# A change to a kernel

A Trainium2 kernel in raw Bass. Each change is traced through the code before it is run; then its result is given, and at the end why.

## The inputs

From the reference program:

~~~python
D_MODEL = 1024
BATCH = 1
SEQ = 1024
DEPTH = 1
N_META = 16
RWKV_HEADS = 8
HEAD_SIZE = 64
RWKV_WIDTH = RWKV_HEADS * HEAD_SIZE
CONV_GROUPS = 8
CONV_WIDTH = D_MODEL // 2
CONV_K = 3
DECAY_LORA = 64
AAA_LORA = 64
GATE_LORA = 128
N_EXPERTS = 32
TOP_K = 4
D_FF = D_MODEL
SWIGLU_ALPHA = 1.702
SWIGLU_LIMIT = 7.0
MOE_BLOCK = 128
NORM_EPS = 1e-5
LNX_EPS = 64e-5
IN_COLS = 3 * RWKV_WIDTH + 3 * CONV_WIDTH + 2 * D_MODEL
kernel_name = "hybrid_rwkv7_shortconv_moe_block"
_drawn_inputs = setup_inputs
def setup_inputs(seed: int = 0) -> dict:
    key = jax.random.key(seed)
    ks = iter(jax.random.split(key, 48))
    f32 = jnp.float32
    R, C, D = RWKV_WIDTH, CONV_WIDTH, D_MODEL
    def nrm(shape, scale):
        return scale * jax.random.normal(next(ks), shape, f32)
    def uni(shape):
        return jax.random.uniform(next(ks), shape, f32, 0.2, 0.8)
    n = jnp.arange(R, dtype=f32) / (R - 1)
    w0_base = (-6.5 + 5.0 * n ** 0.85)[None, :]
    return {
        "x": nrm((BATCH, SEQ, D), 1.0),
        "meta_tokens": nrm((N_META, D), 1.0),
        "ln1_g": 1.0 + nrm((DEPTH, D), 0.01),
        "w_in": nrm((DEPTH, D, IN_COLS), D ** -0.5),
        "mu_r": uni((DEPTH, R)),
        "mu_k": uni((DEPTH, R)),
        "mu_v": uni((DEPTH, R)),
        "mu_w": uni((DEPTH, D)),
        "mu_a": uni((DEPTH, D)),
        "mu_g": uni((DEPTH, D)),
        "w0": w0_base + nrm((DEPTH, R), 0.1),
        "w_w1": nrm((DEPTH, D, DECAY_LORA), D ** -0.5),
        "w_w2": nrm((DEPTH, DECAY_LORA, R), 0.1 * DECAY_LORA ** -0.5),
        "a0": nrm((DEPTH, R), 0.1),
        "w_a1": nrm((DEPTH, D, AAA_LORA), D ** -0.5),
        "w_a2": nrm((DEPTH, AAA_LORA, R), AAA_LORA ** -0.5),
        "w_g1": nrm((DEPTH, D, GATE_LORA), D ** -0.5),
        "w_g2": nrm((DEPTH, GATE_LORA, R), GATE_LORA ** -0.5),
        "k_k": 0.85 + nrm((DEPTH, R), 0.05),
        "k_a": 1.0 + nrm((DEPTH, R), 0.05),
        "r_k": nrm((DEPTH, R), 0.1),
        "lnx_g": 1.0 + nrm((DEPTH, R), 0.01),
        "lnx_b": nrm((DEPTH, R), 0.01),
        "w_o_rwkv": nrm((DEPTH, R, D), R ** -0.5),
        "conv_w": nrm((DEPTH, CONV_K, C), CONV_K ** -0.5),
        "w_o_conv": nrm((DEPTH, C, D), C ** -0.5),
        "w_o": nrm((DEPTH, D, D), D ** -0.5),
        "ln2_g": 1.0 + nrm((DEPTH, D), 0.01),
        "w_router": nrm((DEPTH, D, N_EXPERTS), D ** -0.5),
        "b_router": nrm((DEPTH, N_EXPERTS), 0.01),
        "w_e_gate": nrm((DEPTH, N_EXPERTS, D, D_FF), D ** -0.5),
        "b_e_gate": nrm((DEPTH, N_EXPERTS, D_FF), 0.01),
        "w_e_up": nrm((DEPTH, N_EXPERTS, D, D_FF), D ** -0.5),
        "b_e_up": nrm((DEPTH, N_EXPERTS, D_FF), 0.01),
        "w_e_down": nrm((DEPTH, N_EXPERTS, D_FF, D), D_FF ** -0.5),
        "b_e_down": nrm((DEPTH, N_EXPERTS, D), 0.01),
        "lnf_g": 1.0 + nrm((D,), 0.01),
    }
def setup_inputs(seed=0):
    import zlib
    import numpy as np
    out = dict(_drawn_inputs(seed))
    spreads = {}
    factors = {'mu_w': 8.0,
     'w_w1': 6.143,
     'w_w2': 4.264,
     'lnx_g': 13.944,
     'lnx_b': 13.353,
     'b_e_gate': 23.103,
     'b_e_up': 29.151,
     'b_e_down': 53.166,
     'lnf_g': 154.469,
     'ln2_g': 3.18,
     'b_router': 2.936}
    for name, (base, spread) in spreads.items():
        noise = np.random.default_rng([zlib.crc32(name.encode()), seed]).standard_normal(out[name].shape)
        drawn = base * np.exp(spread * noise) if base else spread * noise
        out[name] = jnp.asarray(drawn.astype(out[name].dtype))
    for name, factor in factors.items():
        out[name] = (out[name] * factor).astype(out[name].dtype)
    return out
~~~

## The kernel

This version passes the check below. Parts that the changes do not touch are left out, as marked.

~~~python
from contextlib import ExitStack
import concourse.bass as bass
from concourse import mybir
class Plan:
    def __init__(self, nc, at):
        self.nc, self.at = nc, at
    def __call__(self, name, shape, dt=mybir.dt.float32):
        size = 4
        for n in shape[1:]:
            size *= n
        t = self.nc.alloc_sbuf_tensor_at(name, shape, dt, offset=self.at)
        self.at += (size + 31) // 32 * 32
        return t[(slice(None),) * len(shape)]
def mixing_program(nc, ctx, a, bank, keep, shared):
    f32 = mybir.dt.float32
    f32r = mybir.dt.float32r
    u32 = mybir.dt.uint32
    ALU = mybir.AluOpType
    ACT = mybir.ActivationFunctionType
    AX = mybir.AxisListType
    D = 1024
    META = 16
    TOK = 1040
    NT = 10
    TP = TOK // NT
    KT = D // 128
    RW = 512
    NJ = RW // 128
    HS = 64
    NCH = 4
    CH = TOK // NCH
    NU = 2 * NT
    NB = NU // 4
    LEVELS = 7
    EPS = 1e-5
    LNX_EPS = 64e-5
    DECAY = 0.6065306597126334
    def sem(name):
        return ctx.enter_context(nc.semaphore(name))
# ... lines 40 to 43 left out
    START = shared['start']
    wk = Plan(nc, START)
    AT = wk("AT", [TP, NU, 4, TP])
# ... lines 47 to 52 left out
    X = wk("X", [TP, NU, 128])
# ... lines 54 to 56 left out
    S = wk("S", [128, NT + 1, HS])
    U = wk("U", [TP, NU, HS])
# ... lines 59 to 131 left out
    shared.update(mT=mT, wo_t=wo_t, after_wo=wk.at + 4 * KT * D)
    VEC = {}
# ... lines 134 to 139 left out
    JV = {name: i for i, name in enumerate(('mu_r', 'mu_k', 'mu_v', 'w0', 'a0', 'k_k', 'k_a', 'r_k', 'lnx_g', 'lnx_b'))}
    def pj(name):
        return vj[:, JV[name]:JV[name] + 1]
    TA = 'bkav'
    PE_J = ([('z', c) for c in range(NCH)] + [('p', 'r', 0), ('p', 'r', 1)] + [('n', c) for c in range(NCH)]
# ... lines 145 to 157 left out
    ACT_J = ([('p', 'k', c) for c in range(NCH)] + [(x, c) for c in range(NCH) for x in 'za'] + ['sq', ('p', 'r', 0), ('p', 'r', 1)]
# ... lines 159 to 162 left out
    DVE_J = (['k_d', 'k', 'kkr'] + [('cs', c) for c in range(NT)]
# ... lines 164 to 174 left out
    POOL_J = ['vj', 'w2', 'wg2', 'T0', 'R0']
    class Order:
        def __init__(self, sem, labels):
            self.sem, self.labels, self.next = sem, {x: i for i, x in enumerate(labels)}, 0
            assert len(self.labels) == len(labels)
        def done(self, eng, label, j, passed=None):
            eng.wait_ge(self.sem, j * len(self.labels) + self.labels[label] + 1)
            if passed is not None:
                eng.sem_inc(passed, 1)
        def mark(self, ins, label):
            assert self.labels[label] == self.next, label
            self.next = (self.next + 1) % len(self.labels)
            ins.then_inc(self.sem, 1)
# ... lines 188 to 232 left out
    def cols(w, c0, n=128):
        return w[:, bass.ds(c0, n)].rearrange("(k p) c -> p k c", p=128)
    def x_tile(t):
        if t == 0:
            return [((0, META), a['meta_tokens']), ((META, TP), a['x'][0:TP - META, :])]
        return [((0, TP), a['x'][TP * t - META:TP * (t + 1) - META, :])]
# ... lines 239 to 257 left out
        def load(i, c0):
            sp.dma_start(ring[:, i, :, :], cols(w_in, c0)).then_inc(ring_in[i], 16)
# ... lines 260 to 278 left out
        def load_gate(d, into, arrived, i):
            if i < 2:
                sp.dma_start(into[:, i, :, :], cols(w_in, d * 128 + 6 * RW + D * i)).then_inc(arrived[i], 16)
            else:
                sp.dma_start(into[:, 2, 0:4, :], cols(a['w_o_rwkv'], d * 128)).then_inc(arrived[2], 16)
                sp.dma_start(into[:, 2, 4:8, :], cols(a['w_o_conv'], d * 128)).then_inc(arrived[2], 16)
        def load_gates(d, into, arrived):
            for i in range(3):
                load_gate(d, into, arrived, i)
# ... lines 288 to 307 left out
        def step(ins):
            n[0] += 1
            ins.then_inc(pool_c, 1)
            pool.wait_ge(pool_c, n[0])
        def select(out, op, base, pattern, cm, fill):
            step(nc.gpsimd.affine_select(out=out, in_=out, compare_op=op, fill=fill, base=base, pattern=pattern,
                                         channel_multiplier=cm))
# ... lines 315 to 346 left out
    def evac_groups():
        return ((0, 4), (4, 8), (8, 10))
    def on_scalar(act):
        for t in range(NT):
# ... lines 351 to 358 left out
            if t == 1:
                act.wait_ge(vec_ps, 1)
                nc.scalar.activation(vec[:, :], bank[7][:, 0:84], ACT.Copy).then_inc(vec_done, 1)
        for m in range(2):
            for c in range(NCH):
                act.wait_ge(lora_ps, 4 * m + c + 1)
                nc.scalar.activation(o1[:, m, CH * c:CH * (c + 1)], bank[c % 2][:, 0:CH], ACT.Copy).then_inc(lora_ev, 1)
                nc.scalar.activation(o2[:, m, 1 + CH * c:1 + CH * (c + 1)], bank[2 + c % 2][:, 0:CH], ACT.Copy).then_inc(lora_ev, 1)
        act.wait_ge(lora_mix, 4)
        nc.scalar.activation(lw[0:64, :], o1[0:64, 0, :], ACT.Tanh).then_inc(lora_done, 1)
        nc.scalar.activation(lw[64:128, :], o1[64:128, 0, :], ACT.Copy).then_inc(lora_done, 1)
        nc.scalar.activation(lg[:, :], o1[:, 1, :], ACT.Sigmoid).then_inc(lora_done, 1)
        with act.Fori(0, NJ) as j:
            act.wait_ge(col_free, j + 1)
            pool_j.done(act, 'vj', j)
            def project_out(x, c, bk):
                act_j.mark(nc.scalar.activation(pb[:, 'rkv'.index(x), 2 + CH * c:2 + CH * (c + 1)], bank[bk][:, 0:CH], ACT.Copy),
                           ('p', x, c))
# ... lines 377 to 438 left out
        def tokens_hi(c):
            nc.scalar.activation(xm_hi[:, :, CH * c:CH * (c + 1)], xnT[:, :, CH * c:CH * (c + 1)], ACT.Copy
                                 ).then_inc(xm_hi_done, 1)
        def weights_hi(i, arrived):
            act.wait_ge(ring_in[i], arrived)
            nc.scalar.activation(ring_hi[:, i, :, :], ring[:, i, :, :], ACT.Copy).then_inc(ring_hi_done, 1)
        def weights2_hi(i, arrived):
            act.wait_ge(ring2_in[i], arrived)
            nc.scalar.activation(ring2_hi[i][:, :, :], ring2[:, i, :, :], ACT.Copy).then_inc(ring2_hi_done, 1)
        act.wait_ge(col_free, NJ + 1)
        tokens_hi(0)
# ... lines 450 to 481 left out
        def xnT_copy(t):
            dve.wait_ge(xnT_ps, t + 1)
            for h in range(2):
                nc.vector.tensor_tensor(xnT[:, 4 * h:4 * h + 4, TP * t:TP * (t + 1)],
                                        bank[2 * (t % 2) + h][:, 0:4 * TP].rearrange("p (k t) -> p k t", k=4),
                                        vec[:, VEC['ln1_g'] + 4 * h:VEC['ln1_g'] + 4 * h + 4].unsqueeze(2).to_broadcast(
                                            [128, 4, TP]), ALU.mult).then_inc(xnT_done, 1)
# ... lines 489 to 519 left out
        def tt(label, out, a_, b_, op):
            dve_j.mark(nc.vector.tensor_tensor(out, a_, b_, op), label)
        def stt(label, out, in0, s, in1, op0, op1):
            dve_j.mark(nc.vector.scalar_tensor_tensor(out=out, in0=in0, scalar=s, in1=in1, op0=op0, op1=op1), label)
        def chunks(x):
            return x.rearrange("p (c t) -> p c t", t=TP)
# ... lines 526 to 528 left out
            def shift_mix(x, dst):
                i = 'rkv'.index(x)
                act_j.done(dve, ('p', x, NCH - 1), j)
                tt(x + '_d', dst[:, :], pb[:, i, 1:TOK + 1], pb[:, i, 2:TOK + 2], ALU.subtract)
                dve_j.done(dve, x + '_d', j)
                stt(x, dst[:, :], dst[:, :], pj('mu_' + x), pb[:, i, 2:TOK + 2], ALU.mult, ALU.add)
# ... lines 535 to 608 left out
            dve_j.mark(nc.vector.tensor_copy(S[:, 1, :], np_[:, 0, :]), ('S', 0))
# ... lines 610 to 642 left out
        def tokens_lo(c):
            dve.wait_ge(xm_hi_done, c + 1)
            t = slice(CH * c, CH * (c + 1))
            nc.vector.tensor_tensor(xm_lo[:, :, t], xnT[:, :, t], xm_hi[:, :, t].bitcast(f32), ALU.subtract
                                    ).then_inc(xm_lo_done, 1)
        def weights_lo(i, n):
            dve.wait_ge(ring_hi_done, n)
            nc.vector.tensor_tensor(ring_lo[:, i, :, :], ring[:, i, :, :], ring_hi[:, i, :, :].bitcast(f32), ALU.subtract
                                    ).then_inc(ring_lo_done, 1)
        def weights2_lo(i, n):
            dve.wait_ge(ring2_hi_done, n)
            nc.vector.tensor_tensor(ring2_lo[:, i, :, :], ring2[:, i, :, :], ring2_hi[i][:, :, :].bitcast(f32), ALU.subtract
                                    ).then_inc(ring2_lo_done, 1)
# ... lines 656 to 701 left out
    def on_tensor(pe):
# ... lines 703 to 715 left out
        for m in range(2):
            for c in range(NCH):
# ... lines 718 to 723 left out
                ins.then_inc(lora_ps, 1)
        def mm(ps, lhsT, rhs, start=True, stop=True):
            return nc.tensor.matmul(ps, lhsT, rhs, start=start, stop=stop)
        def hp(h):
            return slice(HS * h, HS * (h + 1))
        def tp(c):
            return slice(TP * c, TP * (c + 1))
        def project_keys():
            for c in range(NCH):
                for k in range(KT):
                    ins = mm(bank[2 + c][:, 0:CH], ring[:, 1, k, :], xnT[:, k, CH * c:CH * (c + 1)], k == 0, k == KT - 1)
                ins.then_inc(k_ps, 1)
# ... lines 736 to 889 left out
        def three(ps, w_hi, w_lo, t, start, stop):
            mm(ps, w_hi, xm_hi[:, t[0], t[1]], start, False)
            mm(ps, w_hi, xm_lo[:, t[0], t[1]], False, False)
            return mm(ps, w_lo, xm_hi[:, t[0], t[1]], False, stop)
# ... lines 894 to 935 left out
def experts_program(nc, ctx, a, bank, shared, out):
# ... lines 937 to 939 left out
    ALU = mybir.AluOpType
    ACT = mybir.ActivationFunctionType
    AX = mybir.AxisListType
    D = 1024
    META = 16
    TOK = 1040
    NT = 10
    TP = TOK // NT
    KT = D // 128
    E = 32
    TOPK = 4
    LIMIT = 7.0
    ALPHA = 1.702
    EPS = 1e-5
    ROWS = 128
    OV = 32
    WIDE = ROWS + OV
    MAXR = shared['rounds']
    MAXB = shared['blocks']
    HK, HC = 4, 512
    NPIECE = 12
    NRING = 4
    NRAW = 6
    LEAD = 3
    NGOT = 5
# ... lines 965 to 968 left out
    def sem(name):
        return ctx.enter_context(nc.semaphore(name))
    gate_ps, up_ps, y_ps, ov_ps, tx_ps, ta_ps = bank[0], bank[1], bank[2:4], bank[4:6], bank[6], bank[7]
# ... lines 972 to 1004 left out
    before = rt("before", [TP, NT + 1, E])
# ... lines 1006 to 1034 left out
    def raw_piece(j):
        s = j % NRAW
        return raw_first[:, s, :, :] if s < 4 else raw_rest[:, s - 4, :, :]
# ... lines 1038 to 1043 left out
    x_ov = ex("x_ov", [128, KT, OV])
# ... lines 1045 to 1052 left out
    a_ov = ex("a_ov", [128, KT, OV])
    y_rows = ex("y_rows", [ROWS, D])
    yo_rows = ex("yo_rows", [128, 2, 128])
# ... lines 1056 to 1088 left out
    bias_lo_done = sem("bias_lo_done")
    bias_out = sem("bias_out")
    kind_done = sem("kind_done")
    def sems(name, n):
        return [sem(f"{name}{i}") for i in range(n)]
    raw_in = sems("raw_in", NRAW)
    hi_done = sem("hi_done")
    lo_done = sem("lo_done")
    piece_used = sem("piece_used")
    bias_got = sem("bias_got")
    gu_read = sems("gu_read", 2)
    sig_done = sems("sig_done", 2)
    glu_mid = sems("glu_mid", 2)
    glu_done = sems("glu_done", 2)
    aT_ps = sems("aT_ps", 2)
    ahi_done = sem("ahi_done")
    alo_done = sem("alo_done")
    aov_done = sem("aov_done")
    y_read = sems("y_read", 2)
    pe_passed = sem("pe_passed_e")
    idx_in = sems("idx_in", 2)
# ... lines 1110 to 1126 left out
    X_WIDE = (7, 8, 9, 10)
    LAST_COUNTS = (TOK - 1) // ROWS
    def x_bank(f, wide):
        return ov_ps[0] if f == 1 and not wide else tx_ps
    def piece_of(j):
        if j < 8:
            return (w_gate, w_up)[j // 2 % 2], j % 2, j // 4
        return w_down, (j - 8) // 2, j % 2
    def on_sync(sp):
# ... lines 1136 to 1148 left out
                sp.dma_start(bias_rows_d[:, :, 1, :], bias_lo.bitcast(f32)).then_inc(bias_out, 16)
        sp.wait_ge(table_done, 1)
        n_wide = sp.value_load(starts[0:1, MAXR + 1:MAXR + 2], min_val=1, max_val=E)
        rounds = sp.value_load(table[0:1, MAXR + 1:MAXR + 2], min_val=2, max_val=MAXR - 1)
        sp.wait_ge(hn_out[0], 16 * (NT // 2))
        sp.wait_ge(hn_out[1], 16 * (NT // 2))
        sp.wait_ge(bias_out, 32)
        def load(e_reg, n, j, wide):
            if wide:
                sp.wait_ge(piece_used, n + 1 - NRAW + NRING)
            else:
                sp.wait_ge(lo_done, n + 1 - NRAW + NRING)
            sp.sem_inc(sp_passed, 1)
            load_now(e_reg, j)
        def load_now(e_reg, j):
            w, kh, ch = piece_of(j)
            sp.dma_start(raw_piece(j).rearrange("p k c -> p (k c)"),
                         w[bass.ds(e_reg, 1), kh, ch, :, :].rearrange("a p c -> (a p) c")).then_inc(raw_in[j % NRAW], 16)
        e0 = sp.value_load(table[0:1, 0:1], min_val=0, max_val=E - 1)
        sp.wait_ge(lo_done, NRING)
        for j in range(NRAW):
            load_now(e0, j)
        for first, last, wide in ((0, n_wide, True), (n_wide, rounds, False)):
            with sp.Fori(first, last) as r:
                e = sp.value_load(table[0:1, bass.ds(r, 1)], min_val=0, max_val=E - 1)
                e_next = sp.value_load(table[0:1, bass.ds(r + 1, 1)], min_val=0, max_val=E - 1)
                for j in range(NRAW, NPIECE + NRAW):
                    load(e if j < NPIECE else e_next, r * NPIECE + j, j % NPIECE, wide)
        sp.wait_ge(piece_used, rounds * NPIECE + NRING)
        sp.sem_inc(sp_passed, 1)
        sp.dma_start(gf_b, lnf_g.partition_broadcast(TP)).then_inc(gf_in, 16)
        for t in range(NT):
            sp.wait_ge(fin_done, t + 1)
            if t == 0:
                sp.dma_start(out[0:TP - META, :], fin[META:TP, 0, :]).then_inc(out_done[0], 16)
            else:
                sp.dma_start(out[TP * t - META:TP * (t + 1) - META, :], fin[:, t % 2, :]).then_inc(out_done[t % 2], 16)
        sp.wait_ge(out_done[0], 16 * (NT // 2))
        sp.wait_ge(out_done[1], 16 * (NT // 2))
    def on_gpsimd(pool):
# ... lines 1189 to 1194 left out
        nc.gpsimd.iota(iota_e, pattern=[[1, E]], base=0, channel_multiplier=0,
                       allow_small_or_imprecise_dtypes=True).then_inc(pool_const, 1)
        nc.gpsimd.iota(iota_q, pattern=[[1, MAXR + 1]], base=0, channel_multiplier=0,
                       allow_small_or_imprecise_dtypes=True).then_inc(pool_const, 1)
        nc.gpsimd.memset(kind_f, 1.0).then_inc(pool_const, 1)
        pool.wait_ge(pool_const, 6)
# ... lines 1201 to 1224 left out
        def gather(r, wide):
            start = pool.value_load(starts[0:1, bass.ds(r, 1)], min_val=0, max_val=(MAXB - 2) * ROWS)
            pool.dma_start(idx_t[:, 0:1], rowtok_d[bass.ds(start, ROWS), :]).then_inc(idx_in[0], 16)
            if wide:
                pool.dma_start(idx_t[0:OV, 1:2], rowtok_d[bass.ds(start + ROWS, OV), :]).then_inc(idx_in[1], 16)
            pool.wait_ge(idx_in[0], r * 16 + 16)
            pool.sem_inc(pool_passed, 1)
            nc.gpsimd.indirect_dma_start(out=x_rows, out_offset=None, in_=hn_d,
                                         in_offset=bass.IndirectOffsetOnAxis(ap=idx_t[:, 0:1], axis=0)).then_inc(rows_in[0], 16)
            if wide:
                pool.wait_ge(idx_in[1], r * 16 + 16)
                pool.sem_inc(pool_passed, 1)
                nc.gpsimd.indirect_dma_start(out=xo_rows[0:OV, :], out_offset=None, in_=hn_d,
                                             in_offset=bass.IndirectOffsetOnAxis(ap=idx_t[0:OV, 1:2], axis=0)
                                             ).then_inc(rows_in[1], 16)
        def get_biases(r):
            e = pool.value_load(table[0:1, bass.ds(r, 1)], min_val=0, max_val=E - 1)
            pool.dma_start(bias_t[0:6, :], bias_d[bass.ds(e, 1), :, :].rearrange("a n c -> (a n) c")).then_inc(bias_got, 16)
        gather(0, True)
        get_biases(0)
        for first, last, wide in ((0, n_wide, True), (n_wide, rounds, False)):
            with pool.Fori(first, last) as r:
                pool.wait_ge(rows_in[0], r * 16 + 16)
                if wide:
                    pool.wait_ge(rows_in[1], r * 16 + 16)
                pool.wait_ge(xT_ps[3 if wide else 1], r + 1)
                gather(r + 1, wide)
                pool.wait_ge(piece_used, r * NPIECE + 10 + NRING)
                pool.sem_inc(pool_passed, 1)
                get_biases(r + 1)
        pool.wait_ge(y_out[0], rounds * 16 + 16)
        pool.wait_ge(y_out[1], n_wide * 64 + 64)
        pool.wait_ge(bias_got, rounds * 16 + 16)
        pool.wait_ge(lo_done, rounds * NPIECE + NRING + LEAD)
        for s in range(LEAD, NRAW):
            pool.wait_ge(raw_in[s], rounds * 16 * (NPIECE // NRAW) + 16)
        pool.wait_ge(hi_done, rounds * NPIECE + NRING)
        pool.sem_inc(pool_passed, 1)
        for t in range(NT):
# ... lines 1264 to 1270 left out
    def on_scalar(act):
        for t in range(NT + 1):
            if t == 3:
                act.wait_ge(bias_in, 48)
                nc.scalar.activation(bias_hi, bias_rows, ACT.Copy).then_inc(bias_hi_done, 1)
                act.wait_ge(pool_const, 8)
                nc.scalar.activation(kind_row, kind_f, ACT.Copy).then_inc(kind_done, 1)
                nc.scalar.activation(kind_ov, kind_f[:, :, 0:OV], ACT.Copy).then_inc(kind_done, 1)
            if t >= 1:
                u = t - 1
# ... lines 1281 to 1283 left out
                for h in range(2):
                    nc.scalar.activation(hnT[:, u % 2, 4 * h:4 * h + 4, :],
                                         bank[4 + h][:, 0:4 * TP].rearrange("p (k t) -> p k t", k=4),
                                         ACT.Copy).then_inc(hnT_done, 1)
            if t < NT:
                act.wait_ge(wo_add, 2 * (t + 1))
# ... lines 1290 to 1300 left out
        def split_hi(n, use, j):
            act.wait_ge(raw_in[j % NRAW], use)
            act.wait_ge(piece_used, n + 1)
            nc.scalar.activation(w_hi[:, j % NRING, :, :], raw_piece(j), ACT.Copy).then_inc(hi_done, 1)
        def x_hi_part(r, f, wide):
            act.wait_ge(xT_ps[f], r + 1)
            tx = x_bank(f, wide)[:, :].rearrange("p (k s) -> p k s", k=4)
            if f < 2:
                nc.scalar.activation(x_hi[:, 4 * f:4 * f + 4, :], tx, ACT.Copy).then_inc(xhi_done[f], 1)
            else:
                nc.scalar.activation(x_ov[:, 4 * (f - 2):4 * (f - 2) + 4, :], tx[:, :, 0:OV], ACT.Copy).then_inc(xov_done[f - 2], 1)
        def a_hi_part(r, h):
            act.wait_ge(aT_ps[0], r * 2 + h + 2)
            nc.scalar.activation(a_hi[:, 4 * h:4 * h + 4, :], ta_ps[:, :].rearrange("p (k s) -> p k s", k=4),
                                 ACT.Copy).then_inc(ahi_done, 1)
        def a_ov_part(r, h):
            act.wait_ge(aT_ps[1], r * 2 + h + 2)
            nc.scalar.activation(a_ov[:, 4 * h:4 * h + 4, :], ta_ps[:, 0:128].rearrange("p (c s) -> p c s", c=4),
                                 ACT.Copy).then_inc(aov_done, 1)
        for j in range(NRING):
            split_hi(j, 16, j)
        for f in range(4):
            x_hi_part(0, f, True)
        for first, last, wide in ((0, n_wide, True), (n_wide, rounds, False)):
            with act.Fori(first, last) as r:
                for j in range(NPIECE):
                    jn = j + NRING
                    if j == 8:
                        a_hi_part(r, 1)
                        if wide:
                            x_hi_part(r + 1, 1, wide)
                    split_hi(r * NPIECE + jn, r * (16 * NPIECE // NRAW) + 16 * (jn // NRAW) + 16, jn % NPIECE)
                    if j in (10, 11):
                        n = j - 10
                        if j == 10:
                            act.wait_ge(y_out[0], r * 16 + 16)
                            if wide:
                                act.wait_ge(y_out[1], r * 64 + 64)
                        act.wait_ge(piece_used, r * NPIECE + j + 1 + NRING)
                        nc.scalar.activation(y_rows[:, HC * n:HC * (n + 1)], y_ps[n][:, :], ACT.Copy).then_inc(y_read[0], 1)
                        if wide:
                            nc.scalar.activation(yo_rows[:, n, :], ov_ps[n][:, 0:128], ACT.Copy).then_inc(y_read[1], 1)
                    if j in (1, 5):
                        h = j // 4
                        act.wait_ge(gu_read[0], r * 4 + 2 * h + 3)
                        act.wait_ge(glu_done[0], r * 2 + h + 1)
                        nc.scalar.activation(s_t, g_t, ACT.Sigmoid, scale=ALPHA).then_inc(sig_done[0], 1)
                        if wide:
                            act.wait_ge(gu_read[1], r * 4 + 2 * h + 3)
                            act.wait_ge(glu_done[1], r * 2 + h + 1)
                            nc.scalar.activation(s_ov, g_ov, ACT.Sigmoid, scale=ALPHA).then_inc(sig_done[1], 1)
                    if j == 4 and wide:
                        a_hi_part(r, 0)
                    if j == 5:
                        if wide:
                            a_ov_part(r, 0)
                        else:
                            a_hi_part(r, 0)
                    if j == 7:
                        for f in range(1 if wide else 2):
                            x_hi_part(r + 1, f, wide)
                    if wide:
                        if j == 9:
                            a_ov_part(r, 1)
                        if j in (9, 10):
                            x_hi_part(r + 1, X_WIDE.index(j), wide)
                act.wait_ge(y_read[0], r * 2 + 4)
                start = act.value_load(starts[0:1, bass.ds(r, 1)], min_val=0, max_val=(MAXB - 2) * ROWS)
                act.dma_start(ys_d[bass.ds(start, ROWS), :], y_rows).then_inc(y_out[0], 16)
                if wide:
                    act.wait_ge(y_read[1], r * 2 + 4)
                    for c in range(4):
                        act.dma_start(ys_d[bass.ds(start + ROWS, OV), :].rearrange("t (n c x) -> c t n x", n=2, c=4)[c],
                                      yo_rows[OV * c:OV * (c + 1), :, :]).then_inc(y_out[1], 16)
        for t in range(NT):
            act.wait_ge(sum_done, TOPK * (t + 1))
# ... lines 1377 to 1382 left out
    def on_vector(dve):
        steps = [0]
        def link(ins):
            steps[0] += 1
            ins.then_inc(route, 1)
            dve.wait_ge(route, steps[0])
# ... lines 1389 to 1393 left out
        def choose(u):
            dve.wait_ge(logit_ps, u + 1)
            nc.vector.tensor_tensor(lg[:, u % 2, :], bank[6 + u % 2][0:TP, 0:E], br_b, ALU.add).then_inc(lg_read, 1)
            dve.wait_ge(lg_read, u + 1)
            link(nc.vector.max(top_v[:, u, :], lg[:, u % 2, :]))
            nc.vector.max_index(top_i[:, u, :], top_v[:, u, :], lg[:, u % 2, :]).then_inc(top_done, 1)
        for t in range(NT):
            if t % 2 == 0:
                dve.wait_ge(h_in[t // 2], 48 if t == 0 else 32)
            for n in range(2):
                dve.wait_ge(wo_ps, 2 * t + n + 1)
# ... lines 1405 to 1499 left out
        def split_lo(n, j):
            dve.wait_ge(hi_done, n + 1)
            nc.vector.tensor_tensor(w_lo[:, j % NRING, :, :], raw_piece(j),
                                    w_hi[:, j % NRING, :, :].bitcast(f32), ALU.subtract).then_inc(lo_done, 1)
        def x_lo_part(r, f, wide):
            dve.wait_ge(xhi_done[f], r + 1)
            part = (slice(None), slice(4 * f, 4 * f + 4), slice(None))
            nc.vector.tensor_tensor(x_lo[part], x_bank(f, wide)[:, :].rearrange("p (k s) -> p k s", k=4), x_hi[part].bitcast(f32),
                                    ALU.subtract).then_inc(xlo_done[f], 1)
        def a_lo_part(r, h):
            dve.wait_ge(ahi_done, r * 2 + h + 1)
            part = (slice(None), slice(4 * h, 4 * h + 4), slice(None))
            nc.vector.tensor_tensor(a_lo[part], ta_ps[:, :].rearrange("p (k s) -> p k s", k=4), a_hi[part].bitcast(f32),
                                    ALU.subtract).then_inc(alo_done, 1)
        for j in range(LEAD):
            split_lo(j, j)
        for f in range(2):
            x_lo_part(0, f, True)
        for first, last, wide in ((0, n_wide, True), (n_wide, rounds, False)):
            main = (gate_ps[:, :], up_ps[:, :], g_t, s_t, u_t)
            over_ = (ov_ps[0][:, 0:128], ov_ps[1][:, 0:128], g_ov, s_ov, u_ov)
            tiles = (main, over_) if wide else (main,)
            with dve.Fori(first, last) as r:
                for j in range(NPIECE):
                    h = j // 4
                    if j in (1, 5):
                        dve.wait_ge(piece_used, r * NPIECE + j + 1 + NRING)
                        for t, (gp, up, g, s, u) in enumerate(tiles):
                            nc.vector.tensor_scalar(g, gp, LIMIT, None, ALU.min).then_inc(gu_read[t], 1)
                    if j in (3, 7):
                        dve.wait_ge(piece_used, r * NPIECE + j + 1 + NRING)
                        for t, (gp, up, g, s, u) in enumerate(tiles):
                            dve.wait_ge(aT_ps[t], r * 2 + h + 1)
                            nc.vector.tensor_scalar(u, up, LIMIT, -LIMIT, ALU.min, ALU.max).then_inc(gu_read[t], 1)
                        for t, (gp, up, g, s, u) in enumerate(tiles):
                            dve.wait_ge(gu_read[t], r * 4 + 2 * h + 4)
                            nc.vector.scalar_tensor_tensor(out=u, in0=u, scalar=1.0, in1=g, op0=ALU.add, op1=ALU.mult
                                                           ).then_inc(glu_mid[t], 1)
                        for t, (gp, up, g, s, u) in enumerate(tiles):
                            dve.wait_ge(glu_mid[t], r * 2 + h + 1)
                            dve.wait_ge(sig_done[t], r * 2 + h + 1)
                            nc.vector.tensor_tensor(u, u, s, ALU.mult).then_inc(glu_done[t], 1)
                    if j == 6 and not wide:
                        a_lo_part(r, 0)
                    if j == 7 and wide:
                        x_lo_part(r + 1, 0, wide)
                    if j == 8:
                        a_lo_part(r, 1)
                    if j == (8 if wide else 9):
                        x_lo_part(r + 1, 1, wide)
                    split_lo(r * NPIECE + j + LEAD, (j + LEAD) % NPIECE)
                    if j == 4 and wide:
                        a_lo_part(r, 0)
                    if j == 8 and not wide:
                        x_lo_part(r + 1, 0, wide)
        dve.wait_ge(gf_in, 16)
        def finish(t):
            dve.wait_ge(fstd_done, t + 1)
            nc.vector.reciprocal(frs[:, t:t + 1], frs[:, t:t + 1]).then_inc(frs_done, 1)
            dve.wait_ge(frs_done, t + 1)
            if t >= 2:
                dve.wait_ge(out_done[t % 2], 16 * (t // 2))
            nc.vector.scalar_tensor_tensor(out=fin[:, t % 2, :], in0=h_all[:, t, :], scalar=frs[:, t:t + 1], in1=gf_b,
                                           op0=ALU.mult, op1=ALU.mult).then_inc(fin_done, 1)
# ... lines 1564 to 1574 left out
    def on_tensor(pe):
        def project_out(t, n):
            if t == 0:
                pe.wait_ge(wo_in[n], 16)
            if t >= 2:
                pe.wait_ge(wo_add, 2 * (t - 2) + n + 1)
            for k in range(KT):
                ins = nc.tensor.matmul(bank[2 * (t % 2) + n][0:TP, :], mT[:, k, TP * t:TP * (t + 1)],
                                       wo_t[:, k, 512 * n:512 * (n + 1)], start=k == 0, stop=k == KT - 1)
            ins.then_inc(wo_ps, 1)
# ... lines 1585 to 1613 left out
        nc.tensor.matmul(bank[0][0:TP, 0:NT * E], ones[:, 0:TP], before[:, 0:NT, :].rearrange("p t e -> p (t e)"),
                         start=False, stop=True).then_inc(rank_ps, 1)
        nc.tensor.matmul(bank[1][0:TP, 0:E], ones[:, 0:TP], before[:, NT, :], start=True, stop=True).then_inc(rank_ps, 1)
        pe.wait_ge(table_done, 1)
        n_wide = pe.value_load(starts[0:1, MAXR + 1:MAXR + 2], min_val=1, max_val=E)
        rounds = pe.value_load(table[0:1, MAXR + 1:MAXR + 2], min_val=2, max_val=MAXR - 1)
        pe.wait_ge(kind_done, 1)
        def x_part(r, f, wide):
            pe.wait_ge(rows_in[f // 2], r * 16 + 16)
            if wide and f in (1, 2):
                pe.wait_ge(xlo_done[f - 1], r + 1)
            if f == 3:
                pe.wait_ge(xov_done[0], r + 1)
            for k in range(4):
                c = (4 * (f % 2) + k) * 128
                ins = nc.tensor.transpose(x_bank(f, wide)[:, k * 128:(k + 1) * 128], (x_rows, xo_rows)[f // 2][:, c:c + 128], ident[:, :])
            ins.then_inc(xT_ps[f], 1)
        def a_part(r, h, wide):
            pe.wait_ge(glu_done[0], r * 2 + h + 2)
            pe.wait_ge(alo_done, r * 2 + h + 1)
            if wide:
                pe.wait_ge(aov_done, r * 2 + h + 1)
            for k in range(4):
                ins = nc.tensor.transpose(ta_ps[:, k * 128:(k + 1) * 128], u_t[:, k * 128:(k + 1) * 128], ident[:, :])
            ins.then_inc(aT_ps[0], 1)
        def a_ov_part(r, h):
            pe.wait_ge(glu_done[1], r * 2 + h + 2)
            pe.wait_ge(alo_done, r * 2 + h + 2)
            nc.tensor.transpose(ta_ps[:, 0:128], u_ov, ident[:, :]).then_inc(aT_ps[1], 1)
        def products(ps, m_hi, m_lo, slot, k0, start, stop):
            for k in range(HK):
                hi, lo = m_hi[:, k0 + k, :], m_lo[:, k0 + k, :]
                nc.tensor.matmul(ps[:, :], hi, w_hi[:, slot, k, :], start=start and k == 0, stop=False)
                nc.tensor.matmul(ps[:, :], hi, w_lo[:, slot, k, :], start=False, stop=False)
                ins = nc.tensor.matmul(ps[:, :], lo, w_hi[:, slot, k, :], start=False, stop=stop and k == HK - 1)
            return ins
        def ov_products(ps, m, j, k0, start, stop):
            for k in range(HK):
                for c in range(4):
                    ins = nc.tensor.matmul(ps[OV * c:OV * (c + 1), 0:128], m[:, k0 + k, :], raw_piece(j)[:, k, 128 * c:128 * (c + 1)],
                                           start=start and k == 0, stop=stop and k == HK - 1)
            return ins
        def ov_bias(ps, kind, c0, start, stop):
            for c in range(4):
                ins = nc.tensor.matmul(ps[OV * c:OV * (c + 1), 0:128], kind_ov[:, kind, :],
                                       bias_t[:, c0 + 128 * c:c0 + 128 * (c + 1)].bitcast(f32), start=start, stop=stop)
            return ins
        for f in range(4):
            x_part(0, f, True)
        for first, last, wide in ((0, n_wide, True), (n_wide, rounds, False)):
            with pe.Fori(first, last) as r:
                for j in range(8):
                    g, h = j // 2, j // 4
                    ps = (gate_ps, up_ps)[g % 2]
                    pe.wait_ge(lo_done, r * NPIECE + j + 1 + NRING)
                    if j == 0:
                        for f in range(2):
                            pe.wait_ge(xlo_done[f], r + 1)
                    if j % 2 == 0:
                        pe.wait_ge(gu_read[0], r * 4 + g + 1)
                    ins = products(ps, x_hi, x_lo, j % NRING, HK * (j % 2), j % 2 == 0, False)
                    if j == 1:
                        pe.wait_ge(bias_got, r * 16 + 16)
                    if j % 2 == 1:
                        ins = nc.tensor.matmul(ps[:, :], kind_row[:, g % 2, :], bias_t[:, HC * h:HC * (h + 1)],
                                               start=False, stop=True)
                    if wide:
                        if j == 0:
                            for f in range(2):
                                pe.wait_ge(xov_done[f], r + 1)
                        if j in (0, 2):
                            pe.wait_ge(y_read[1], r * 2 + 1 + j // 2)
                        if j % 2 == 0:
                            pe.wait_ge(gu_read[1], r * 4 + g + 1)
                        ins = ov_products(ov_ps[g % 2], x_ov, j, HK * (j % 2), j % 2 == 0, False)
                        if j % 2 == 1:
                            ins = ov_bias(ov_ps[g % 2], g % 2, HC * h, False, True)
                    ins.then_inc(piece_used, 1)
                    if j == 4 and wide:
                        a_part(r, 0, wide)
                    if j == 5:
                        if wide:
                            a_ov_part(r, 0)
                        else:
                            a_part(r, 0, wide)
                for j in range(8, NPIECE):
                    n, k0 = j % 2, HK * ((j - 8) // 2)
                    if j == 9:
                        a_part(r, 1, wide)
                    if wide:
                        x_part(r + 1, X_WIDE.index(j - 1), wide)
                    elif j == 8:
                        for f in range(2):
                            x_part(r + 1, f, wide)
                    pe.wait_ge(lo_done, r * NPIECE + j + 1 + NRING)
                    pe.wait_ge(alo_done, r * 2 + 2 + (j - 8) // 2)
                    if j < 10:
                        pe.wait_ge(y_read[0], r * 2 + 1 + n)
                        nc.tensor.matmul(y_ps[n][:, :], kind_row[:, 2, :], bias_t[:, HC * n:HC * (n + 1)],
                                         start=True, stop=False)
                    ins = products(y_ps[n], a_hi, a_lo, j % NRING, k0, False, j >= 10)
                    if wide:
                        if j == 10:
                            a_ov_part(r, 1)
                        pe.wait_ge(aov_done, r * 2 + 2 + (j - 8) // 2)
                        if j < 10:
                            pe.wait_ge(gu_read[1], r * 4 + 5 + n)
                            ov_bias(ov_ps[n], 2, HC * n, True, False)
                        ins = ov_products(ov_ps[n], a_ov, j, k0, False, j >= 10)
                    ins.then_inc(piece_used, 1)
            if wide:
                pe.wait_ge(aov_done, n_wide * 2 + 1)
                pe.wait_ge(y_read[1], n_wide * 2 + 2)
                for f in range(2):
                    pe.wait_ge(xov_done[f], n_wide + 1)
                pe.sem_inc(pe_passed, 1)
    return on_sync, on_gpsimd, on_scalar, on_vector, on_tensor
def program(nc, a, out):
    f32 = mybir.dt.float32
    u32 = mybir.dt.uint32
    TOK, D, E, TOPK, ROWS = 1040, 1024, 32, 4, 128
    TP, NT = 104, 10
    MINB = TOK * TOPK // ROWS
    MAXB = (TOK * TOPK + E * (ROWS - 1)) // ROWS + 4
    MAXR = (TOK * TOPK + E * (ROWS - 1)) // ROWS + 2
    with ExitStack() as ctx:
        bank = [ctx.enter_context(nc.psum_tensor(f"bank{i}", [128, 512], f32)) for i in range(8)]
        hn_d = nc.dram_tensor("hn_d", (TOK, D), f32).ap()
        ys_d = nc.dram_tensor("ys_d", (MAXB * ROWS, D), f32).ap()
        rowtok_d = nc.dram_tensor("rowtok_d", (MAXB * ROWS, 1), u32).ap()
        bias_d = nc.dram_tensor("bias_d", (E, 6, D), f32).ap()
        keep = Plan(nc, (nc.sbuf_base + 63) // 64 * 64)
        shared = dict(ident=keep("ident", [128, 128]), eps_t=keep("eps_t", [128, 1]))
        shared.update(gates=keep("gates", [TP, NT, TOPK]), dest=keep("dest", [TP, NT * TOPK], u32))
# ... lines 1748 to 1751 left out
        shared['zero_out'] = ctx.enter_context(nc.semaphore("zero_out"))
        for name in ("wo_add", "gate_mul"):
            shared[name] = ctx.enter_context(nc.semaphore(name))
        shared["h_in"] = [ctx.enter_context(nc.semaphore(f"h_in{n}")) for n in range(NT // 2)]
        shared["wo_in"] = [ctx.enter_context(nc.semaphore(f"wo_in{n}")) for n in range(2)]
        ys_rest = [ys_d[b * ROWS:(b + 2) * ROWS, :].rearrange("(p b) d -> p (b d)", b=2) for b in range(MINB, MAXB, 2)]
        shared.update(hn_d=hn_d, ys_d=ys_d, rowtok_d=rowtok_d, bias_d=bias_d, blocks=MAXB, rounds=MAXR, ys_rest=ys_rest,
                      rowtok_rows=rowtok_d.rearrange("(q s) a -> q (s a)", s=ROWS), zeroed=16 * (1 + len(ys_rest)))
# ... lines 1760 to 1764 left out
        def _(sp):
            for part in (mixing, experts):
                part[0](sp)
        @block.gpsimd
        def _(pool):
            for part in (mixing, experts):
                part[1](pool)
        @block.scalar
        def _(act):
            for part in (mixing, experts):
                part[2](act)
        @block.vector
        def _(dve):
            for part in (mixing, experts):
                part[3](dve)
        @block.tensor
        def _(pe):
            for part in (mixing, experts):
                part[4](pe)
_INS = ['x', 'meta_tokens', 'ln1_g', 'w_in', 'mu_r', 'mu_k', 'mu_v', 'mu_w', 'mu_a', 'mu_g', 'w0', 'w_w1', 'w_w2', 'a0', 'w_a1', 'w_a2',
        'w_g1', 'w_g2', 'k_k', 'k_a', 'r_k', 'lnx_g', 'lnx_b', 'w_o_rwkv', 'conv_w', 'w_o_conv', 'w_o', 'ln2_g', 'w_router', 'b_router',
        'w_e_gate', 'b_e_gate', 'w_e_up', 'b_e_up', 'w_e_down', 'b_e_down', 'lnf_g']
def kernel(**inputs):
# ... lines 1788 to 1793 left out
    for name in _INS:
# ... lines 1795 to 1798 left out
        ap = nc.dram_tensor(f"in_{name}", x.shape, _mybir.dt.from_np(x.dtype), kind="ExternalInput").ap()
        a[name] = ap if name in ('meta_tokens', 'lnf_g') else ap[0]
    out = nc.dram_tensor("out_0", (1024, 1024), _mybir.dt.float32, kind="ExternalOutput").ap()
# ... lines 1802 to 1805 left out
~~~

## The check

Each version is built for the chip and then run in the instruction-level simulator with its race detector on. The run must end, and the outputs must be finite and agree with the reference within bounds. A version can fail by a data race, a semaphore race, a deadlock, NaN or inf, wrong values, a read of memory that it has not written, or a refusal by the build. The simulator fills memory that was never written with NaN and refuses most reads of bytes that still belong to an earlier tile.

## Change 1, to the kernel above

~~~diff
--- before.py
+++ after.py
@@ -1095,6 +1095,7 @@
     hi_done = sem("hi_done")
     lo_done = sem("lo_done")
     piece_used = sem("piece_used")
+    ov_used = sem("ov_used")
     bias_got = sem("bias_got")
     gu_read = sems("gu_read", 2)
     sig_done = sems("sig_done", 2)
@@ -1155,7 +1156,7 @@
         sp.wait_ge(bias_out, 32)
         def load(e_reg, n, j, wide):
             if wide:
-                sp.wait_ge(piece_used, n + 1 - NRAW + NRING)
+                sp.wait_ge(ov_used, n + 1 - NRAW)
             else:
                 sp.wait_ge(lo_done, n + 1 - NRAW + NRING)
             sp.sem_inc(sp_passed, 1)
@@ -1338,8 +1339,10 @@
                                 act.wait_ge(y_out[1], r * 64 + 64)
                         act.wait_ge(piece_used, r * NPIECE + j + 1 + NRING)
                         nc.scalar.activation(y_rows[:, HC * n:HC * (n + 1)], y_ps[n][:, :], ACT.Copy).then_inc(y_read[0], 1)
-                        if wide:
-                            nc.scalar.activation(yo_rows[:, n, :], ov_ps[n][:, 0:128], ACT.Copy).then_inc(y_read[1], 1)
+                        if wide and j == 11:
+                            act.wait_ge(ov_used, r * NPIECE + NPIECE)
+                            for n in range(2):
+                                nc.scalar.activation(yo_rows[:, n, :], ov_ps[n][:, 0:128], ACT.Copy).then_inc(y_read[1], 1)
                     if j in (1, 5):
                         h = j // 4
                         act.wait_ge(gu_read[0], r * 4 + 2 * h + 3)
@@ -1525,10 +1528,14 @@
                     if j in (1, 5):
                         dve.wait_ge(piece_used, r * NPIECE + j + 1 + NRING)
                         for t, (gp, up, g, s, u) in enumerate(tiles):
+                            if t == 1:
+                                dve.wait_ge(ov_used, r * NPIECE + j + 1)
                             nc.vector.tensor_scalar(g, gp, LIMIT, None, ALU.min).then_inc(gu_read[t], 1)
                     if j in (3, 7):
                         dve.wait_ge(piece_used, r * NPIECE + j + 1 + NRING)
                         for t, (gp, up, g, s, u) in enumerate(tiles):
+                            if t == 1:
+                                dve.wait_ge(ov_used, r * NPIECE + j + 1)
                             dve.wait_ge(aT_ps[t], r * 2 + h + 1)
                             nc.vector.tensor_scalar(u, up, LIMIT, -LIMIT, ALU.min, ALU.max).then_inc(gu_read[t], 1)
                         for t, (gp, up, g, s, u) in enumerate(tiles):
@@ -1677,18 +1684,17 @@
                     if j % 2 == 1:
                         ins = nc.tensor.matmul(ps[:, :], kind_row[:, g % 2, :], bias_t[:, HC * h:HC * (h + 1)],
                                                start=False, stop=True)
-                    if wide:
-                        if j == 0:
+                    ins.then_inc(piece_used, 1)
+                    if wide and j % 2 == 1:
+                        if j == 1:
                             for f in range(2):
                                 pe.wait_ge(xov_done[f], r + 1)
-                        if j in (0, 2):
+                        if j in (1, 3):
                             pe.wait_ge(y_read[1], r * 2 + 1 + j // 2)
-                        if j % 2 == 0:
-                            pe.wait_ge(gu_read[1], r * 4 + g + 1)
-                        ins = ov_products(ov_ps[g % 2], x_ov, j, HK * (j % 2), j % 2 == 0, False)
-                        if j % 2 == 1:
-                            ins = ov_bias(ov_ps[g % 2], g % 2, HC * h, False, True)
-                    ins.then_inc(piece_used, 1)
+                        pe.wait_ge(gu_read[1], r * 4 + g + 1)
+                        ov_products(ov_ps[g % 2], x_ov, j - 1, 0, True, False)
+                        ov_products(ov_ps[g % 2], x_ov, j, HK, False, False)
+                        ov_bias(ov_ps[g % 2], g % 2, HC * h, False, True).then_inc(ov_used, 2)
                     if j == 4 and wide:
                         a_part(r, 0, wide)
                     if j == 5:
@@ -1712,15 +1718,18 @@
                         nc.tensor.matmul(y_ps[n][:, :], kind_row[:, 2, :], bias_t[:, HC * n:HC * (n + 1)],
                                          start=True, stop=False)
                     ins = products(y_ps[n], a_hi, a_lo, j % NRING, k0, False, j >= 10)
+                    ins.then_inc(piece_used, 1)
                     if wide:
                         if j == 10:
                             a_ov_part(r, 1)
-                        pe.wait_ge(aov_done, r * 2 + 2 + (j - 8) // 2)
-                        if j < 10:
-                            pe.wait_ge(gu_read[1], r * 4 + 5 + n)
-                            ov_bias(ov_ps[n], 2, HC * n, True, False)
-                        ins = ov_products(ov_ps[n], a_ov, j, k0, False, j >= 10)
-                    ins.then_inc(piece_used, 1)
+                        if n == 1:
+                            pe.wait_ge(aov_done, r * 2 + 2 + (j - 8) // 2)
+                            for m in range(2):
+                                if j == 9:
+                                    pe.wait_ge(gu_read[1], r * 4 + 5 + m)
+                                    ov_bias(ov_ps[m], 2, HC * m, True, False)
+                                ins = ov_products(ov_ps[m], a_ov, j - 1 + m, k0, False, j == 11)
+                            ins.then_inc(ov_used, 2)
             if wide:
                 pe.wait_ge(aov_done, n_wide * 2 + 1)
                 pe.wait_ge(y_read[1], n_wide * 2 + 2)
~~~

### Trace

1. The hunks, in order:
 - Names: a new semaphore `ov_used`.
 - Sync `load`: the wide wait moves from `piece_used` to `ov_used >= n + 1 - NRAW`. It touches the raw ring.
 - Scalar: both `yo_rows` copies move to j == 11, after `ov_used >= r*12 + 12`. They touch `ov_ps` and `y_read[1]`.
 - Vector: reads of `ov_ps` for t == 1 at j = 1, 3, 5, 7 gain `ov_used >= r*12 + j + 1`.
 - Tensor j < 8: `piece_used` is incremented before the overflow work. That work runs at odd j for two pieces and increments `ov_used` by 2.
 - Tensor j >= 8: `piece_used` follows the main products. Overflow bias and products for both banks run at j = 9 and 11, then `ov_used` +2.

2. Values of `ov_used`. In round r it reaches 12r+2, +4, +6, +8 at j = 1, 3, 5, 7, then +10 at j = 9 and +12 at j = 11. It starts at 0, as its waits carry no `NRING`. `piece_used` carries a base of 4, so piece j of round r brings it to 12r + j + 5.

3. Is a raw slot overwritten too early? Loading n = 12r+6 replaces piece 0 and waits for 12r+1, which is met at 12r+2, after pieces 0 and 1 are used by `ov_products`. Loading n = 12r+11 waits for 12r+6, met after j = 5. The last load, n = 12r+17, waits for 12r+12, after j = 11. The splits of a piece precede its overflow read, since `pe.wait_ge(lo_done, r * NPIECE + j + 1 + NRING)` stands above it. The slots are protected, also at the change to narrow rounds.

4. Do the paired indices match? At j = 1 the calls use pieces 0 and 1 with k0 = 0 and 4. At j = 9, `j - 1 + m` gives 8 and 9 for banks 0 and 1, k0 = 0. At j = 11 it gives 10 and 11, k0 = 4. `start` is True only on the first use, and at j = 9 `ov_bias(..., True, False)` opens each bank. The four c strips of a call occupy separate 32-partition quadrants, so by the Trainium skill's PSUM page a start in one strip leaves the bits of another alone. The arithmetic is preserved.

5. Can the rounds lock? Piece 10 is converted by Scalar at j = 6 and needs a load waiting for 12r+5, hence the overflow at j = 5. Tensor j = 5 needs `lo_done` of piece 5, produced by Vector at j = 2, plus `gu_read[1] >= 4r+3`, produced by Vector at j = 1 after `ov_used >= 12r+2`. Vector j = 3 needs 12r+4 from Tensor j = 3, which needs piece 3, split at Vector j = 0. Vector j = 7 needs 12r+8, from Tensor j = 7, whose piece 7 was split at Vector j = 4.

6. The tail: Scalar j = 10 converts piece 14, whose load waits for 12r+9, met by Tensor j = 9. Scalar j = 11 converts piece 15, whose load waits for 12r+10, also met there. Tensor j = 11 needs `aov_done >= 2r+3`. That comes from Scalar's `a_ov_part(r, 1)` at j = 9, fed by Tensor's transpose at j = 10. Scalar then waits for 12r+12, and the next round's `y_read[1]` waits are at Tensor j = 1 and 3. The cycle does not close.

7. Overflow banks: Vector's reads now have their own `ov_used` waits, and Scalar's two copies wait for 12r+12. Tensor writes them again at j = 1 and 3 only after `y_read[1] >= 2r+1` and `2r+2`, and at j = 5 and 7 after `gu_read[1]`. Is bank ov_ps[1] protected at j = 9? `gu_read[1] >= r*4 + 5 + m` gives 4r+6 for m = 1, after the fourth read on a base of 2. The inner reuse of `n` on Scalar has no later reader in the iteration. These closed.

8. `piece_used` now says less than before, so its unchanged waiters need testing. Scalar's `split_hi` waits for `n + 1`, guarding `w_hi` and, through `hi_done`, `w_lo`; overflow work does not read `w_hi` or `w_lo`. Scalar's y copies read `y_ps` only. The final Sync wait comes after narrow rounds and is behind all overflow work in Tensor's order.

9. One waiter remains, on GpSimd: `pool.wait_ge(piece_used, r * NPIECE + 10 + NRING)`, then `get_biases(r + 1)`, a DMA into `bias_t[0:6, :]`. For r = 0 the value is 14, which is piece 9's increment. Does anything after that increment still read `bias_t`?

10. At Tensor j = 9 the order is: `products(y_ps[1], ...)`, `ins.then_inc(piece_used, 1)` reaching 14, `pe.wait_ge(aov_done, 2)`, then for m = 0 and 1 a wait on `gu_read[1]` and `ov_bias(ov_ps[m], 2, HC * m, True, False)`. `ov_bias` uses `bias_t[:, c0 + 128 * c:...]` as its moving operand, eight matmuls in all. Before the change these stood ahead of the increment for pieces 8 and 9; now all eight follow it.

11. Could another wait hold the DMA back? Earlier in its iteration GpSimd waits on `rows_in[0]`, `rows_in[1]` and `xT_ps[3] >= r+1`, whose transposes belong to the preceding round or prologue. `gather(r + 1, wide)` waits on `idx_in`, filled by its own small DMAs. None is signalled after Tensor's j = 9 overflow bias, and GpSimd never waits on `ov_used`. `bias_t` has one buffer with no round index. So the DMA for round r+1 and the reads for round r are unordered, in every wide round starting at r = 0, and `n_wide` is at least 1. The DMA's latency may let the old values be read in practice, but the Trainium skill's architecture page says engines synchronise only through semaphores, so latency orders nothing.

12. The other bias uses are sound: the row biases at j = 1 through 7 and both `y_ps` biases precede the 14. The certain fault is the DMA write into `bias_t` against the `ov_bias` reads at j = 9. It occurs in the first wide round, and the search of the other waits turned up no deadlock or bad index ahead of it. The race detector should report an unordered SBUF write and read; wrong numbers are the lesser possibility.

Verdict before the run: it fails with a data race (chance of passing: 4 in 100).

### Result

The version failed with a data race.

~~~text
RaceCondition: Single-core race (core 0)
WRITE(bias_t_199) without proper synchronization with prior op READ(bias_t_199) which is PE instruction #7020, but this WRITE is only synchronized with PE instructions through #7019. The current op is SDMA packets on SWDGE queue 0 (qPoolDynamic) engines 0,1,2,3,4,5 (#49 on engine 0).
Prior Instruction I-8116 :  PE Matmult wait:S[gu_read1]>=R[PE_tmp_8113] out=[dt.float32@bank4_set:[[512, 32], [1, 128]]] in=[dt.float32@bias_t_199_set:[[1024, 128], [1, 128]], dt.float32@kind_ov_132_set+64:[[96, 128], [1, 32]]] start_tensor_calc=True stop_tensor_calc=False tile_size=(128, 32) tile_position=(0, 0) 
Current Instruction I-1190 :  PL DMACopy out=[dt.float32r@bias_t_199_set:[[1024, 6], [1, 1024]], R64[Pool_bcreg0_lo:Pool_bcreg0_hi]] in=[dt.float32@bias_d_set:R[Pool_tmp_1188][[1024, 6], [1, 1024]], R64[Pool_bcreg0_lo:Pool_bcreg0_hi]] queue=qPoolDynamic mode=Copy oob_is_err=True cce_op=AluOpType.bypass single_packet=False ant_dge_precooked=False  update:S[bias_got]+=16
~~~

## Trying a fix

Steps 9 to 11 found it. READ #7020 takes `kind_ov` at +64 (kind 2) into `bank4`, quadrant 0: the first `ov_bias` at j = 9. The six-row WRITE is `get_biases`, released by `piece_used` through #7019. Its wide wait needs `ov_used` at 12r + 10; narrow rounds keep `piece_used`.

~~~diff
--- before.py
+++ after.py
@@ -1251,5 +1251,8 @@
                 pool.wait_ge(xT_ps[3 if wide else 1], r + 1)
                 gather(r + 1, wide)
-                pool.wait_ge(piece_used, r * NPIECE + 10 + NRING)
+                if wide:
+                    pool.wait_ge(ov_used, r * NPIECE + 10)
+                else:
+                    pool.wait_ge(piece_used, r * NPIECE + 10 + NRING)
                 pool.sem_inc(pool_passed, 1)
                 get_biases(r + 1)
~~~

The increment to 12r + 10 sits on the last overflow product of j = 9, behind all eight `ov_bias` matmuls and both `y_ps` biases in Tensor order. GpSimd issues `gather(r + 1, wide)` before this wait, and Tensor needs the new `bias_got` only at j = 1 of the next round, so no cycle forms. All `ov_used` increments come from Tensor in order. What remains is a second fault hidden behind the first. Chance of passing: 91 in 100.

The patched version passed the check.

The pass confirms that the new wait orders the DMA behind the round's `bias_t` reads and that no second fault lay behind it for this input; the patched version was not run on a chip. The patch cures the fault. It gives up no part of the change: the next biases load after the overflow work of j = 9, as they did in the original kernel. Narrow rounds keep their old wait. Sync's last wait on `piece_used`, before its DMA into `gf_b`, no longer covers by itself the overflow work at j = 11 of the last wide round if no narrow round follows, but Sync has already waited for `ov_used` at 12r + 12 before the last load of that round.

## Why change 1 failed

The deciding rule comes from the message and the Trainium skill's architecture page: only semaphores order engines, and a wait covers only what stands at or before the increment it counts. In the original kernel the same GpSimd wait sufficed, because `piece_used` was incremented after the overflow work. TensorE matmuls complete in program order, so an increment on a later matmul covers the earlier reads. A chip could take the next round's biases as well; how often is not run.

The trace in hindsight. The trace's forecast was right. Steps 9 to 11 decided it: the value 14, the eight later reads, and no other wait holding the DMA. Step 8's remark that the final Sync wait "comes after narrow rounds" assumes that `rounds` exceeds `n_wide`; the lines that compute them are left out, and the printed bounds do not prove it. The result confirms step 11's missing order. The patched version, which keeps the rest of the change, bears out for this input the deadlock, bank, index and ring checks of steps 3 to 7.

To carry over. When a change moves a progress semaphore's increment ahead of some work, list every waiter on that semaphore on every engine, including prefetch DMAs, and check each buffer the moved work still reads, small operands such as biases included.
